# A change to a kernel

A Trainium2 kernel in Tile. Each change is traced through the code before it is run; then its result is given, and at the end why.

## The inputs

From the reference program:

~~~python
D_MODEL = 2048
BATCH = 1
SEQ = 256
DEPTH = 1
DEC_BATCH = 1
DEC_SEQ = 32
PAST_LEN = 128
CHUNK = 64
A_DK = 128
A_DV = 128
A_W = D_MODEL // 2
A_HEADS = A_W // A_DK
B_W = D_MODEL // 2
B_HEADDIM = 64
B_HEADS = B_W // B_HEADDIM
B_GROUPS = 2
B_DSTATE = 128
CONV_W = 4
B_CONV_DIM = B_W + 2 * B_GROUPS * B_DSTATE
C_W = D_MODEL // 2
C_GROUPS = 4
CMLP_CHUNK = 128
N_BRANCH = 3
D_FF = 4 * D_MODEL
IN_SIZES = (A_W, A_W, A_W, A_W, B_W, B_CONV_DIM, B_HEADS, C_W, C_W, N_BRANCH * D_MODEL)
IN_TOTAL = 4 * A_W + B_W + B_CONV_DIM + B_HEADS + 2 * C_W + N_BRANCH * D_MODEL
NORM_EPS = 1e-6
LB_FLOOR = 1e-30
kernel_name = 'hybrid_hgrn2_ssd_gmlp_stream_step'
~~~

The reference program's inputs, by name, type and shape:

~~~text
x_prompt: float32 [1, 256, 2048]
x_sample: float32 [1, 32, 2048]
state_hgrn: float32 [1, 1, 8, 128, 128]
state_ssm: float32 [1, 1, 16, 64, 128]
state_conv: float32 [1, 1, 3, 1536]
c_prompt: float32 [1, 2048]
c_sample: float32 [1, 2048]
norm1_g: float32 [1, 2048]
norm2_g: float32 [1, 2048]
w_mod: float32 [1, 2048, 12288]
b_mod: float32 [1, 12288]
w_in: float32 [1, 2048, 14864]
hgrn_lb: float32 [1, 1024]
hgrn_onorm_g: float32 [1, 1024]
ssm_conv_w: float32 [1, 4, 1536]
ssm_conv_b: float32 [1, 1536]
ssm_dt_bias: float32 [1, 16]
ssm_a_log: float32 [1, 16]
ssm_d: float32 [1, 16]
ssm_onorm_g: float32 [1, 1024]
cmlp_ln_g: float32 [1, 1024]
cmlp_ln_b: float32 [1, 1024]
cmlp_ws: float32 [1, 4, 128, 128]
cmlp_bs: float32 [1, 4, 128]
w_branch: float32 [1, 3072, 2048]
w_out: float32 [1, 2048, 2048]
w_up: float32 [1, 2048, 8192]
w_down: float32 [1, 8192, 2048]
final_g: float32 [2048]
~~~

## The kernel

This version passes the check below.

~~~python
from contextlib import ExitStack
from itertools import chain
import concourse.bass as bass
import concourse.tile as tile
from concourse import mybir
from concourse.masks import make_identity
from concourse._compat import with_exitstack
F32 = mybir.dt.float32
F32R = mybir.dt.float32r
U8 = mybir.dt.uint8
AF = mybir.ActivationFunctionType
ALU = mybir.AluOpType
PSUM = bass.MemoryType.PSUM
P = 128
D = 2048
NB = D // P
SEQ, DEC = 256, 32
T = SEQ + DEC
TX = T + 2
CH = ((0, 128), (128, 128), (256, 32))
SEGS = ((0, SEQ, 0), (SEQ, DEC, 1))
AH = 8
BH, BP, BG = 16, 64, 2
CVB = 12
DFF = 8192
EPS = 1e-6
LN2_50 = 34.657359027997264
COL_Q, COL_F, COL_I, COL_G = 0, 1024, 2048, 3072
COL_Z, COL_XBC, COL_DT = 4096, 5120, 6656
COL_U, COL_V, COL_GATE = 6672, 7696, 8720
@with_exitstack
def tile_step(ctx, tc, io, outs):
    nc = tc.nc
    V, S, G, TE = nc.vector, nc.scalar, nc.gpsimd, nc.tensor
    const = ctx.enter_context(tc.tile_pool(name="const", bufs=1))
    wpool = ctx.enter_context(tc.tile_pool(name="wpool", bufs=3))
    hpool = ctx.enter_context(tc.tile_pool(name="hpool", bufs=3 * NB))
    pmain = ctx.enter_context(tc.tile_pool(name="pmain", bufs=4, space=PSUM))
    paux = ctx.enter_context(tc.tile_pool(name="paux", bufs=2, space=PSUM))
    PRIO = 2500
    MTAG = ("raw", 5)
    MOD_PARTS = (2, 4, 3, 5)
    RA, RB, RC = 0.46, 0.46, 0.25
    MODR = 1.5
    RAW, WHI, WLO = 5, 3, 3
    EVB = 6
    EVP = 1500
    uid = [0]
    def nm(s):
        uid[0] += 1
        return f"{s}_{uid[0]}"
    def aux():
        return paux.tile([P, 512], F32, tag="aux", name=nm("aux"))
    mctx = ctx.enter_context(ExitStack())
    mconst = mctx.enter_context(tc.tile_pool(name="mconst", bufs=1))
    blk = mctx.enter_context(tc.tile_pool(name="blk", bufs=33))
    tmp = mctx.enter_context(tc.tile_pool(name="tmp", bufs=8))
    sml = mctx.enter_context(tc.tile_pool(name="sml", bufs=2))
    def bt(name, n=T):
        return blk.tile([P, n], F32, tag="blk", name=nm(name))
    def ht(name, dt=F32R):
        return hpool.tile([P, TX], dt, tag="h", name=nm(name))
    def tt(name, n=T):
        return tmp.tile([P, n], F32, tag="tmp", name=nm(name), padded_shape=[P, 296])
    def et(name):
        return tmp.tile([P, T], F32, tag="ev", name=nm(name), padded_shape=[P, 296], bufs=EVB)
    def t3(name):
        return blk.tile([P, 3, P], F32, tag="t3", name=nm(name), bufs=12)
    def t1(name):
        return sml.tile([P, P], F32, tag="t1", name=nm(name), bufs=6)
    ident = const.tile([P, P], F32, name="ident")
    make_identity(nc, ident)
    ones = const.tile([P, P], F32, name="ones")
    G.memset(ones, 1.0)
    eps_c = const.tile([P, 1], F32, name="eps_c")
    G.memset(eps_c, EPS)
    triu = const.tile([P, P], F32, name="triu")
    G.affine_select(out=triu, in_=ones, pattern=[[1, P]], compare_op=ALU.is_ge,
                    fill=0.0, base=0, channel_multiplier=-1)
    rst = const.tile([P, TX], F32, name="rst")
    G.memset(rst, 1.0)
    for c0, _ in CH:
        G.memset(rst[:, c0:c0 + 1], 0.0)
    selm = const.tile([P, 2], F32, name="selm")
    V.tensor_copy(out=selm, in_=ident[:, 0:2])
    for q in range(1, 4):
        V.tensor_add(out=selm, in0=selm, in1=ident[:, 32 * q:32 * q + 2])
    lv_masks = {}
    def level_mask(pool, L):
        m = t1("lvm")
        if L == 1:
            V.tensor_copy(out=m, in_=ident)
        else:
            h = L // 2
            n = P // L
            G.memset(m, 1.0)
            if n > 1:
                G.affine_select(out=m, in_=m, pattern=[[-L, n], [0, L]], compare_op=ALU.is_ge,
                                fill=0.0, base=0, channel_multiplier=1)
            G.affine_select(out=m, in_=m, pattern=[[L, n], [0, L]] if n > 1 else [[0, L]], compare_op=ALU.is_ge,
                            fill=0.0, base=h - 1, channel_multiplier=-1)
            G.affine_select(out=m, in_=m, pattern=[[0, n], [1, L]] if n > 1 else [[1, L]], compare_op=ALU.is_ge,
                            fill=0.0, base=-h, channel_multiplier=0)
        mu = pool.tile([P, P], U8, name=f"lvm{L}")
        V.tensor_copy(out=mu, in_=m)
        lv_masks[L] = mu
    crow = t1("crow")[0:32]
    with tc.high_priority(offset=2 * PRIO):
        nc.sync.dma_start(out=crow[0:16], in_=io["c_prompt"].rearrange("o (k p) -> (o k) p", p=P))
        nc.sync.dma_start(out=crow[16:32], in_=io["c_sample"].rearrange("o (k p) -> (o k) p", p=P))
    cT = const.tile([P, NB, 32], F32, name="cT")
    V.memset(cT, 0.0)
    with tc.high_priority(offset=2 * PRIO):
        ps = aux()
        TE.transpose(ps[:, 0:32], crow, ident[0:32, 0:32])
        S.activation(out=cT[:, :, 0:2].rearrange("p k s -> p s k"),
                     in_=ps[:, 0:32].rearrange("p (s k) -> p s k", s=2), func=AF.Silu)
    xrow = {}
    def load_x(engines, small):
        for i in range(6):
            w = min(3, NB - 3 * i) * P
            for c, (t0, n) in enumerate(CH[:2]):
                xrow[c, i] = t3("xt").rearrange("p a b -> p (a b)")[:, 0:w]
                engines[i // 3].dma_start(out=xrow[c, i], in_=io["x_prompt"][0, t0:t0 + n, i * 3 * P:i * 3 * P + w])
        for i in range(8):
            xrow[2, i] = small("xs", 2 * P)[0:DEC]
            G.dma_start(out=xrow[2, i], in_=io["x_sample"][0, :, i * 2 * P:(i + 1) * 2 * P])
    def transpose_x(j):
        ps = aux()
        for c, (t0, n) in enumerate(CH):
            i, k = divmod(j, 2 if c == 2 else 3)
            TE.transpose(ps[:, t0:t0 + n], xrow[c, i][:, k * P:(k + 1) * P], ident[0:n, 0:n])
        return ps
    with tc.high_priority(offset=2 * PRIO):
        load_x((S, nc.sync), bt)
    off = {}
    lists = ([("b_mod", 96), ("norm1_g", 16), ("norm2_g", 16)],
             [("hgrn_lb", 8), ("hgrn_onorm_g", 8), ("ssm_conv_w", 48), ("ssm_conv_b", 12), ("ssm_onorm_g", 8),
              ("cmlp_ln_g", 8), ("cmlp_ln_b", 8), ("final_g", 16)])
    pcols = []
    def load_params(i):
        tot = sum(n for _, n in lists[i])
        rows = t1("prow")[0:tot]
        r = 0
        for name, n in lists[i]:
            ap = io[name]
            if name == "ssm_conv_w":
                src = ap.rearrange("o j (k p) -> (o j k) p", p=P)
            elif name == "final_g":
                src = ap.rearrange("(k p) -> k p", p=P)
            else:
                src = ap.rearrange("o (k p) -> (o k) p", p=P)
            if i:
                G.dma_start(out=rows[r:r + n], in_=src)
            else:
                with tc.high_priority(offset=2 * PRIO):
                    nc.sync.dma_start(out=rows[r:r + n], in_=src)
            off[name] = (i, r)
            r += n
        cols = const.tile([P, tot], F32, name=f"pcol{i}")
        ps = aux()
        TE.transpose(ps[:, 0:tot], rows, ident[0:tot, 0:tot])
        V.tensor_copy(out=cols, in_=ps[:, 0:tot])
        pcols.append(cols)
    load_params(0)
    def par(name, j, n=1):
        i, r = off[name]
        return pcols[i][:, r + j:r + j + n]
    mod = const.tile([P, 6 * NB, 2], F32, name="mod")
    wm = io["w_mod"][0].rearrange("(k p) n -> p k n", p=P)
    def mod_stream(units):
        for u, (c0, w) in enumerate(units):
            ps = paux.tile([P, 512], F32, tag="modps", name=nm("modps"), bufs=2)
            nk = 1024 // w
            for q in range(NB // nk):
                with tc.high_priority(offset=PRIO):
                    raw = wpool.tile([P, nk, w], F32, tag="raw", name=nm("raw"), bufs=RAW)
                    nc.sync.dma_start(out=raw, in_=wm[:, nk * q:nk * (q + 1), c0:c0 + w])
                for i in range(nk):
                    k = nk * q + i
                    cg = k % 4
                    TE.matmul(ps[32 * cg:32 * cg + 32, 0:w], cT[:, k, :], raw[:, i, :],
                              start=k < 4, stop=k >= 12)
                if q == NB // nk - 1:
                    with tc.high_priority(offset=PRIO):
                        sb = wpool.tile([P, 512], F32, tag="modsb", name=nm("modsb"), bufs=1)
                        S.copy(out=sb[:, 0:w], in_=ps[:, 0:w])
                    mod_tail.append((c0 // P, w // P, ps, sb))
                if q == 1:
                    mod_flush()
                yield
        mod_flush()
    def mod_parts(parts):
        for part in parts:
            for half in range(2):
                ps = paux.tile([P, 512], F32, tag="modps", name=nm("modps"), bufs=2)
                c0 = part * D + half * 1024
                for k in range(NB):
                    with tc.high_priority(offset=PRIO):
                        raw = wpool.tile([P, 1024], F32, tag=MTAG[0], name=nm("mraw"), bufs=MTAG[1])
                        nc.sync.dma_start(out=raw, in_=wm[:, k, c0:c0 + 1024])
                    for cg in range(4):
                        TE.matmul(ps[32 * cg:32 * cg + 32, 0:256], cT[:, k, :], raw[:, cg * 256:(cg + 1) * 256],
                                  start=k == 0, stop=k == NB - 1)
                    if k == 1:
                        mod_flush()
                    yield
                with tc.high_priority(offset=PRIO):
                    sb = wpool.tile([P, 256], F32, tag="modsb", name=nm("modsb"), bufs=1)
                    S.copy(out=sb, in_=ps[:, 0:256])
                mod_tail.append((part * NB + half * 8, 0, ps, sb))
        mod_flush()
    mod_tail = []
    def mod_flush():
        while mod_tail:
            j, n, ps, sb = mod_tail.pop()
            if n:
                for b in range(n):
                    TE.matmul(ps[:, 2 * b:2 * b + 2], sb[:, b * P:(b + 1) * P], selm, start=True, stop=True)
                V.tensor_tensor(out=mod[:, j:j + n, :],
                                in0=ps[:, 0:2 * n].rearrange("p (b s) -> p b s", s=2),
                                in1=par("b_mod", j, n).unsqueeze(2).to_broadcast([P, n, 2]), op=ALU.add)
            else:
                for b in range(2):
                    TE.transpose(ps[:, b * P:(b + 1) * P], sb[:, b * P:(b + 1) * P], ident)
                v = ps[:, 0:2 * P].rearrange("p (b g r) -> p g b r", b=2, r=32)
                m = mod[:, j:j + 8, :].rearrange("p (g b) s -> p g b s", b=2)
                V.tensor_tensor(out=m, in0=v[:, :, :, 0:2], op=ALU.add,
                                in1=par("b_mod", j, 8).rearrange("p (g b) -> p g b", b=2).unsqueeze(3)
                                .to_broadcast([P, 4, 2, 2]))
    KG = ((0, 2), (2, 2), (4, 2), (6, 2), (8, 4), (12, 4))
    boot = [(part * D + k0 * P, nk * P) for k0, nk in KG for part in (0, 1)]
    mods = chain(mod_stream(boot), mod_parts(MOD_PARTS))
    mod_count = [0]
    def mod_steps(n):
        for _ in range(n):
            next(mods, None)
            mod_count[0] += 1
    def mod_drain(last):
        todo = 4 * NB + 2 * NB * (MOD_PARTS.index(last) + 1) + 2
        while mod_count[0] < todo:
            mod_steps(1)
    def product(w2d, col0, ncols, ahi, alo, evac, row0=0, n=T):
        evac2 = lambda j0, pts: [evac(j0 + b, p) for b, p in enumerate(pts)]
        nk = len(ahi)
        wv = w2d[row0:row0 + nk * P, :].rearrange("(k p) n -> p k n", p=P)
        for c0 in range(0, ncols, 256):
            product_group(wv, col0 + c0, nk, ahi, alo, evac2, c0 // P, n)
    ticks, mod_rate = [0.0], [RA]
    def product_part(wv, cols, k0, nk, ahi, alo, accs, first):
        with tc.high_priority(offset=PRIO):
            raw = wpool.tile([P, nk, 1024 // nk], F32, tag="raw", name=nm("raw"), bufs=RAW)
            for n, c in enumerate(cols):
                nc.sync.dma_start(out=raw[:, :, n * 256:(n + 1) * 256], in_=wv[:, k0:k0 + nk, c:c + 256])
            whi, wlo = halves(raw)
        pts = [pmain.tile([P, T], F32, tag="mm", name=nm("mm")) for _ in accs]
        for b, pt in enumerate(pts):
            cs = slice(b * P, (b + 1) * P)
            for i in range(nk):
                k = k0 + i
                TE.matmul(pt, whi[:, i, cs], alo[k], start=i == 0, stop=False)
                TE.matmul(pt, whi[:, i, cs], ahi[k], start=False, stop=False)
                TE.matmul(pt, wlo[:, i, cs], ahi[k], start=False, stop=i == nk - 1)
        with tc.high_priority(offset=EVP):
            for acc, pt in zip(accs, pts):
                if first:
                    S.copy(out=acc, in_=pt)
                else:
                    V.tensor_add(out=acc, in0=acc, in1=pt)
    def halves(raw):
        whi = wpool.tile(list(raw.shape), F32R, tag="whi", name=nm("whi"), bufs=WHI)
        wlo = wpool.tile(list(raw.shape), F32R, tag="wlo", name=nm("wlo"), bufs=WLO)
        S.copy(out=whi, in_=raw)
        V.tensor_sub(out=wlo, in0=raw, in1=whi)
        return whi, wlo
    def weights(wv, col, q):
        with tc.high_priority(offset=PRIO):
            raw = wpool.tile([P, 4, 256], F32, tag="raw", name=nm("raw"), bufs=RAW)
            nc.sync.dma_start(out=raw, in_=wv[:, q:q + 4, col:col + 256])
            return halves(raw)
    def product_group(wv, col, nk, ahi, alo, evac, j0, n=T):
        pts = [pmain.tile([P, n], F32, tag="mm", name=nm("mm")) for _ in range(2)]
        for q in range(0, nk, 4):
            whi, wlo = weights(wv, col, q)
            for b in range(2):
                cs = slice(b * P, (b + 1) * P)
                for i in range(4):
                    k = q + i
                    TE.matmul(pts[b], whi[:, i, cs], alo[k], start=k == 0, stop=False)
                    TE.matmul(pts[b], whi[:, i, cs], ahi[k], start=False, stop=False)
                    TE.matmul(pts[b], wlo[:, i, cs], ahi[k], start=False, stop=k == nk - 1)
            ticks[0] += mod_rate[0]
            mod_steps(int(ticks[0]))
            ticks[0] %= 1
        with tc.high_priority(offset=EVP):
            evac(j0, pts)
    rsb = bt("rsb")
    st = sml.tile([P, 3, 10], F32, tag="xst", name="xst", bufs=1)
    V.memset(st, 0.0)
    with tc.high_priority(offset=PRIO):
        for i in range(8):
            for c, src in ((c, xrow.get((c, i))) for c in range(3)):
                if src is not None:
                    n, w = src.shape
                    junk = aux()
                    S.activation(out=junk[0:n, 0:w], in_=src, func=AF.Square, accum_out=st[0:n, c, i:i + 1])
    mod_steps(8)
    V.tensor_reduce(out=st[:, :, 8], in_=st[:, :, 0:8], axis=mybir.AxisListType.X, op=ALU.add)
    S.activation(out=st[:, :, 9], in_=st[:, :, 8], func=AF.Sqrt, scale=1.0 / D, bias=eps_c)
    V.reciprocal(out=st[:, :, 8], in_=st[:, :, 9])
    ps = aux()
    for c, (t0, n) in enumerate(CH):
        TE.matmul(ps[:, t0:t0 + n], st[0:n, c, 8:9].to_broadcast([n, P]), ident[0:n, 0:n],
                  start=True, stop=True)
    V.tensor_copy(out=rsb[:, 0:T], in_=ps[:, 0:T])
    xn = {}
    def make_xn(k0, nk):
        for j in range(k0, k0 + nk):
            ps = transpose_x(j)
            xn[j] = ht("xn", F32)[:, 0:T]
            V.tensor_mul(out=xn[j], in0=ps[:, 0:T], in1=rsb[:, 0:T])
    s1 = const.tile([P, NB, 2], F32, name="s1")
    s2 = const.tile([P, NB, 2], F32, name="s2")
    def mod_scale(dst, name, part, j0, n):
        V.scalar_tensor_tensor(out=dst[:, j0:j0 + n, :], in0=mod[:, part * NB + j0:part * NB + j0 + n, :],
                               scalar=1.0, in1=par(name, j0, n).unsqueeze(2).to_broadcast([P, n, 2]),
                               op0=ALU.add, op1=ALU.mult)
    hhi, hlo = [], []
    def make_h(k0, nk):
        mod_flush()
        mod_scale(s1, "norm1_g", 1, k0, nk)
        for j in range(k0, k0 + nk):
            hf = tt("hf")
            for t0, n, s in SEGS:
                la = S.activation(out=hf[:, t0:t0 + n], in_=xn[j][:, t0:t0 + n], func=AF.Identity,
                             scale=s1[:, j, s:s + 1], bias=mod[:, j, s:s + 1])
            hi, lo = ht("hhi")[:, 0:T], ht("hlo")[:, 0:T]
            V.tensor_copy(out=hi, in_=hf)
            last = V.tensor_sub(out=lo, in0=hf, in1=hi)
            hhi.append(hi)
            hlo.append(lo)
        return last.ins, la.ins
    win = io["w_in"][0]
    wv_in = win.rearrange("(k p) n -> p k n", p=P)
    lbt = mconst.tile([P, 6, AH], F32, name="lbt")
    lb, lnlb, ln1m, om, cdf = (lbt[:, i] for i in range(5))
    def setup_a():
        for L in (128, 64, 32, 16, 8, 4, 2, 1):
            level_mask(const, L)
        tq = lbt[:, 5]
        V.tensor_sub(out=tq, in0=par("hgrn_lb", 0, AH), in1=par("hgrn_lb", 0, AH))
        S.activation(out=tq, in_=tq, func=AF.Exp)
        V.reciprocal(out=lb, in_=tq)
        V.tensor_mul(out=tq, in0=tq, in1=lb)
        V.tensor_sub(out=lb, in0=tq, in1=tq)
        V.tensor_scalar(out=tq, in0=lb, scalar1=1e-30, scalar2=float(2.0 ** 50), op0=ALU.max, op1=ALU.mult)
        S.activation(out=lnlb, in_=tq, func=AF.Ln)
        V.tensor_scalar_add(out=lnlb, in0=lnlb, scalar1=-LN2_50)
        V.tensor_scalar(out=om, in0=lb, scalar1=-1.0, scalar2=1.0, op0=ALU.mult, op1=ALU.add)
        S.activation(out=ln1m, in_=om, func=AF.Ln)
        V.tensor_sub(out=cdf, in0=ln1m, in1=lnlb)
    bA, kA, qA, gA, vA = {}, {}, {}, {}, {}
    def evac_f(h0, pts):
        hs = range(len(pts))
        az, l1, sp = ([et(x) for _ in pts] for x in ("az", "l1", "sp"))
        for i in hs:
            S.activation(out=az[i], in_=pts[i], func=AF.Abs)
        ld = tc.keep_in_program_order(S.preload_act_table_set("natural_log_exp_and_others"))
        with tc.issue_after(ld.ins):
            for i in hs:
                S.activation(out=az[i], in_=az[i], func=AF.Exp, scale=-1.0)
            for i in hs:
                S.activation(out=l1[i], in_=az[i], func=AF.Ln, bias=1.0)
                V.scalar_tensor_tensor(out=sp[i], in0=pts[i], scalar=0.0, in1=l1[i], op0=ALU.max, op1=ALU.add)
                V.scalar_tensor_tensor(out=l1[i], in0=pts[i], scalar=0.0, in1=l1[i], op0=ALU.min, op1=ALU.subtract)
            for i in hs:
                h, ls, dd = h0 + i, l1[i], az[i]
                S.activation(out=dd, in_=ls, func=AF.Abs, bias=cdf[:, h:h + 1])
                S.activation(out=dd, in_=dd, func=AF.Exp, scale=-1.0)
                S.activation(out=dd, in_=dd, func=AF.Ln, bias=1.0)
                kA[h] = bt("kA")
                S.activation(out=kA[h], in_=sp[i], func=AF.Exp, scale=-1.0, bias=ln1m[:, h:h + 1])
                V.tensor_scalar(out=ls, in0=ls, scalar1=ln1m[:, h:h + 1], scalar2=lnlb[:, h:h + 1],
                                op0=ALU.add, op1=ALU.max)
                V.tensor_add(out=ls, in0=ls, in1=dd)
                bA[h] = bt("bA")
                V.tensor_tensor_scan(out=bA[h], data0=rst[:, 0:T], data1=ls, initial=0.0, op0=ALU.mult, op1=ALU.add)
    def to_tokens(dst, src):
        pt = aux()
        for c, (t0, n) in enumerate(CH):
            TE.transpose(pt[0:n, c * P:(c + 1) * P], src[:, t0:t0 + n], ident)
        S.copy(out=dst[:, 0:2], in_=pt[:, 0:2 * P].rearrange("p (c f) -> p c f", c=2))
        V.tensor_copy(out=dst[0:DEC, 2], in_=pt[0:DEC, 2 * P:3 * P])
    def evac_i(h, ps):
        iv = et("iv")
        S.copy(out=iv, in_=ps)
        vA[h] = t3("vA")
        to_tokens(vA[h], iv)
    def evac_q(h, ps):
        qA[h] = bt("qA")
        S.activation(out=qA[h], in_=ps, func=AF.Silu)
    def evac_g(h, ps):
        gA[h] = bt("gA")
        S.activation(out=gA[h], in_=ps, func=AF.Silu)
    oA = {}
    def mixer_a(h):
        q, k, b = qA[h], kA[h], bA[h]
        att = tt("att")
        G.memset(att, 0.0)
        for L in (1, 2, 4, 8, 16, 32, 64, 128):
            W = T if L <= 32 else SEQ
            if L > 1:
                n, hf = W // L, L // 2
                v3 = lambda a: a[:, 0:W].rearrange("p (n l) -> p n l", l=L)
                br = v3(b)[:, :, hf - 1:hf].to_broadcast([P, n, hf])
                z = tt("z")
                zv = v3(z)
                V.tensor_tensor(out=zv[:, :, 0:hf], in0=br, in1=v3(b)[:, :, 0:hf], op=ALU.subtract)
                V.tensor_tensor(out=zv[:, :, hf:L], in0=v3(b)[:, :, hf:L], in1=br, op=ALU.subtract)
                S.activation(out=z[:, 0:W], in_=z[:, 0:W], func=AF.Exp)
                V.tensor_tensor(out=zv[:, :, 0:hf], in0=zv[:, :, 0:hf], in1=v3(k)[:, :, 0:hf], op=ALU.mult)
                V.tensor_tensor(out=zv[:, :, hf:L], in0=zv[:, :, hf:L], in1=v3(q)[:, :, hf:L], op=ALU.mult)
                zl, zr = z, z
            else:
                zl, zr = k, q
            pa = aux()
            for c, (t0, m) in enumerate(CH):
                if t0 < W:
                    TE.matmul(pa[0:m, t0:t0 + m], zl[:, t0:t0 + m], zr[:, t0:t0 + m], start=True, stop=True)
            mk = lv_masks[L]
            V.copy_predicated(out=att[:, 0:SEQ].rearrange("p (c t) -> p c t", t=P),
                              mask=mk.unsqueeze(1).to_broadcast([P, 2, P]),
                              data=pa[:, 0:SEQ].rearrange("p (c t) -> p c t", t=P))
            if W == T:
                V.copy_predicated(out=att[0:DEC, SEQ:T], mask=mk[0:DEC, 0:DEC], data=pa[0:DEC, SEQ:T])
        eb = tt("eb")
        S.activation(out=eb[:, 128:T], in_=b[:, 128:T], func=AF.Exp)
        qe = tt("qe")
        V.tensor_mul(out=qe[:, 128:T], in0=eb[:, 128:T], in1=q[:, 128:T])
        kd = tt("kd")
        for c, (t0, n) in enumerate(CH):
            S.activation(out=kd[:, t0:t0 + n], in_=b[:, t0:t0 + n], func=AF.Exp, scale=-1.0,
                         bias=b[:, t0 + n - 1:t0 + n])
        V.tensor_mul(out=kd, in0=kd, in1=k)
        kt = t3("kt")
        to_tokens(kt, kd)
        sA = t1("sA")
        G.dma_start(out=sA, in_=io["state_hgrn"][0, 0, h])
        pst = aux()
        for c, (t0, n) in enumerate(CH):
            TE.matmul(pst[:, c * P:(c + 1) * P], kt[0:n, c], vA[h][0:n, c], start=True, stop=True)
        st = [t1("stA") for _ in range(3)]
        V.tensor_copy(out=st[0], in_=pst[:, 0:P])
        V.scalar_tensor_tensor(out=st[1], in0=st[0], scalar=eb[:, 255:256], in1=pst[:, P:2 * P],
                               op0=ALU.mult, op1=ALU.add)
        V.scalar_tensor_tensor(out=st[2], in0=sA, scalar=eb[:, 287:288], in1=pst[:, 2 * P:3 * P],
                               op0=ALU.mult, op1=ALU.add)
        G.dma_start(out=outs[2][0, 0, h], in_=st[1])
        G.dma_start(out=outs[5][0, 0, h], in_=st[2])
        po = aux()
        for c, (t0, n) in enumerate(CH):
            TE.matmul(po[:, t0:t0 + n], vA[h][0:n, c], att[0:n, t0:t0 + n], start=True, stop=c == 0)
            if c:
                TE.matmul(po[:, t0:t0 + n], st[0] if c == 1 else sA, qe[:, t0:t0 + n], start=False, stop=True)
        sq = tt("sq")
        S.activation(out=sq, in_=po[:, 0:T], func=AF.Square)
        r = inv_rms(sq, 1.0 / P)
        oA[h] = q
        V.scalar_tensor_tensor(out=oA[h], in0=po[:, 0:T], scalar=par("hgrn_onorm_g", h), in1=r[:, 0:T],
                               op0=ALU.mult, op1=ALU.mult)
        V.tensor_mul(out=oA[h], in0=oA[h], in1=gA[h])
    def inv_rms(sq, scale):
        pq = aux()
        TE.matmul(pq[:, 0:T], ones, sq[:, 0:T], start=True, stop=True)
        r = tt("rms")
        S.activation(out=r[:, 0:T], in_=pq[:, 0:T], func=AF.Sqrt, scale=scale, bias=eps_c)
        V.reciprocal(out=r[:, 0:T], in_=r[:, 0:T])
        return r
    each = lambda ev: (lambda j0, pts: [ev(j0 + b, p) for b, p in enumerate(pts)])
    def split_y(ys):
        his, los = [], []
        for j in range(8):
            hi, lo = ht("yhi")[:, 0:T], ht("ylo")[:, 0:T]
            S.copy(out=hi, in_=ys[j])
            V.tensor_sub(out=lo, in0=ys[j], in1=hi)
            his.append(hi)
            los.append(lo)
        return his, los
    HX = T + 6
    xbc = {}
    cstT = mconst.tile([P, 36], F32, name="cstT")
    def setup_conv():
        cst = sml.tile([36, P], F32, tag="cst", name="cst", bufs=1)
        G.dma_start(out=cst, in_=io["state_conv"][0, 0].rearrange("t (k p) -> (t k) p", p=P))
        ps = aux()
        TE.transpose(ps[:, 0:36], cst, ident[0:36, 0:36])
        V.tensor_copy(out=cstT, in_=ps[:, 0:36])
    cnew = mconst.tile([P, 2, 3, CVB], F32, name="cnew")
    def evac_xbc(j, ps):
        xp = tmp.tile([P, HX], F32, tag="ev", name=nm("xp"), padded_shape=[P, 296], bufs=EVB)
        G.memset(xp[:, 0:3], 0.0)
        S.copy(out=xp[:, 3:3 + SEQ], in_=ps[:, 0:SEQ])
        G.tensor_copy(out=xp[:, 259:262], in_=cstT.rearrange("p (t k) -> p t k", k=CVB)[:, :, j])
        S.copy(out=xp[:, 262:HX], in_=ps[:, SEQ:T])
        G.tensor_copy(out=cnew[:, 0, :, j], in_=xp[:, 256:259])
        G.tensor_copy(out=cnew[:, 1, :, j], in_=xp[:, 291:294])
        cv = tmp.tile([P, 291], F32, tag="ev", name=nm("cv"), padded_shape=[P, 296], bufs=EVB)
        V.tensor_scalar(out=cv, in0=xp[:, 0:291], scalar1=par("ssm_conv_w", j), scalar2=par("ssm_conv_b", j),
                        op0=ALU.mult, op1=ALU.add)
        for i in range(1, 4):
            V.scalar_tensor_tensor(out=cv, in0=xp[:, i:i + 291], scalar=par("ssm_conv_w", i * CVB + j), in1=cv,
                                   op0=ALU.mult, op1=ALU.add)
        xbc[j] = bt("xbc")
        S.activation(out=xbc[j][:, 0:SEQ], in_=cv[:, 0:SEQ], func=AF.Silu)
        S.activation(out=xbc[j][:, SEQ:T], in_=cv[:, 259:291], func=AF.Silu)
    zB = {}
    def evac_z(j, ps):
        zB[j] = bt("zB")
        S.activation(out=zB[j], in_=ps, func=AF.Silu)
    def pair_rows(out, j, rows):
        for a in range(2):
            TE.matmul(out[a * BP:(a + 1) * BP], ident[0:BH, 2 * j + a:2 * j + a + 1].to_broadcast([BH, BP]), rows,
                      start=True, stop=True)
    dtc = mconst.tile([BH, 4], F32, name="dtc")
    dcol = mconst.tile([P, BH // 2], F32, name="dcol")
    def setup_dt():
        with nc.allow_non_contiguous_dma("16 values each"):
            G.dma_start(out=dtc[:, 0:1], in_=io["ssm_dt_bias"].rearrange("o h -> h o"))
            G.dma_start(out=dtc[:, 1:2], in_=io["ssm_a_log"].rearrange("o h -> h o"))
            G.dma_start(out=dtc[:, 2:3], in_=io["ssm_d"].rearrange("o h -> h o"))
        S.activation(out=dtc[:, 3:4], in_=dtc[:, 1:2], func=AF.Exp)
        V.tensor_scalar_mul(out=dtc[:, 3:4], in0=dtc[:, 3:4], scalar1=-1.0)
        ps = aux()
        for j in range(BH // 2):
            pair_rows(ps[:, j:j + 1], j, dtc[:, 2:3])
        V.tensor_copy(out=dcol, in_=ps[:, 0:BH // 2])
    dts = {}
    def do_dt():
        wdt = tmp.tile([P, NB, BH], F32, tag="tmp", name="wdt")
        with nc.allow_non_contiguous_dma("16 columns"):
            G.dma_start(out=wdt, in_=win[:, COL_DT:COL_DT + BH].rearrange("(k p) n -> p k n", p=P))
        wh = tmp.tile([P, NB, BH], F32R, tag="tmp", name="wdth")
        wl = tmp.tile([P, NB, BH], F32R, tag="tmp", name="wdtl")
        S.copy(out=wh, in_=wdt)
        V.tensor_sub(out=wl, in0=wdt, in1=wh)
        ps = aux()
        for k in range(NB):
            TE.matmul(ps[0:BH, 0:T], wh[:, k], hlo[k], start=k == 0, stop=False)
            TE.matmul(ps[0:BH, 0:T], wh[:, k], hhi[k], start=False, stop=False)
            TE.matmul(ps[0:BH, 0:T], wl[:, k], hhi[k], start=False, stop=k == NB - 1)
        z, l1, dt, dd = (tt(x)[0:BH, :] for x in ("zdt", "ldt", "dt", "ddt"))
        ac, ea = (mconst.tile([BH, T], F32, name=x) for x in ("acum", "eacum"))
        S.activation(out=z, in_=ps[0:BH, 0:T], func=AF.Identity, bias=dtc[:, 0:1])
        S.activation(out=l1, in_=z, func=AF.Abs)
        S.activation(out=l1, in_=l1, func=AF.Exp, scale=-1.0)
        S.activation(out=l1, in_=l1, func=AF.Ln, bias=1.0)
        V.scalar_tensor_tensor(out=dt, in0=z, scalar=0.0, in1=l1, op0=ALU.max, op1=ALU.add)
        V.tensor_scalar_mul(out=l1, in0=dt, scalar1=dtc[:, 3:4])
        V.tensor_tensor_scan(out=ac, data0=rst[0:BH, 0:T], data1=l1, initial=0.0, op0=ALU.mult, op1=ALU.add)
        for c, (t0, n) in enumerate(CH):
            S.activation(out=dd[:, t0:t0 + n], in_=ac[:, t0:t0 + n], func=AF.Exp, scale=-1.0,
                         bias=ac[:, t0 + n - 1:t0 + n])
        V.tensor_mul(out=dd, in0=dd, in1=dt)
        S.activation(out=ea[:, 128:T], in_=ac[:, 128:T], func=AF.Exp)
        pt = aux()
        for c, (t0, n) in enumerate(CH):
            for i, a in enumerate((dt, ac, dd)):
                o = (c * 3 + i) * BH
                TE.transpose(pt[0:n, o:o + BH], a[:, t0:t0 + n], ident[0:BH, 0:BH])
        tkm = mconst.tile([P, 3, 3, BH], F32, name="tkm")
        V.tensor_copy(out=tkm[:, 0:2], in_=pt[:, 0:6 * BH].rearrange("p (c i h) -> p c i h", c=2, i=3))
        V.tensor_copy(out=tkm[0:DEC, 2], in_=pt[0:DEC, 6 * BH:9 * BH].rearrange("p (i h) -> p i h", i=3))
        eal = mconst.tile([P, 2, BH], F32, name="eal")
        dg = mconst.tile([BH, 2, BH], F32, name="dg")
        for i, col in enumerate((255, 287)):
            V.tensor_scalar_mul(out=dg[:, i], in0=ident[0:BH, 0:BH], scalar1=ea[:, col:col + 1])
        pe = aux()
        TE.matmul(pe[:, 0:2 * BH], ones[0:BH, :], dg.rearrange("p i h -> p (i h)"), start=True, stop=True)
        V.tensor_copy(out=eal, in_=pe[:, 0:2 * BH].rearrange("p (i h) -> p i h", i=2))
        dts.update(ac=ac, ea=ea, tkm=tkm, eal=eal)
    ssB = {}
    cbB, btB = {}, {}
    def mixer_b_cb(g):
        Bf, Cf = xbc[8 + g], xbc[10 + g]
        pc = aux()
        for c, (t0, n) in enumerate(CH):
            TE.matmul(pc[0:n, t0:t0 + n], Bf[:, t0:t0 + n], Cf[:, t0:t0 + n], start=True, stop=True)
        cb = cbB[g] = bt("cb")
        V.tensor_tensor(out=cb[:, 0:SEQ].rearrange("p (c t) -> p c t", t=P),
                        in0=pc[:, 0:SEQ].rearrange("p (c t) -> p c t", t=P),
                        in1=triu.unsqueeze(1).to_broadcast([P, 2, P]), op=ALU.mult)
        V.tensor_tensor(out=cb[0:DEC, SEQ:T], in0=pc[0:DEC, SEQ:T], in1=triu[0:DEC, 0:DEC], op=ALU.mult)
        btB[g] = t3("btk")
        to_tokens(btB[g], Bf)
    def mixer_b(j):
        g = j // 4
        ac, ea, tkm, eal = (dts[n] for n in ("ac", "ea", "tkm", "eal"))
        Cf, cb, btk = xbc[10 + g], cbB[g], btB[g]
        ssm_rows = lambda ap: ap[0, 0].rearrange("(j a) p n -> j (a p) n", a=2)[j]
        sin = t1("sin")
        G.dma_start(out=sin, in_=ssm_rows(io["state_ssm"]))
        pi = aux()
        TE.transpose(pi[:, 0:P], sin, ident)
        snT = t1("snT")
        S.copy(out=snT, in_=pi[:, 0:P])
        px = aux()
        xdt, xdd, st = t3("xdt"), t3("xdd"), t3("stB")
        for c, (t0, n) in enumerate(CH):
            TE.transpose(px[0:n, c * P:(c + 1) * P], xbc[j][:, t0:t0 + n], ident)
        for i, dst in ((0, xdt), (2, xdd)):
            h2 = lambda a: a.rearrange("p c (h d) -> p c h d", d=BP)
            V.tensor_tensor(out=h2(dst[:, 0:2]), in0=h2(px[:, 0:256].rearrange("p (c f) -> p c f", c=2)),
                            in1=tkm[:, 0:2, i, 2 * j:2 * j + 2].unsqueeze(3).to_broadcast([P, 2, 2, BP]), op=ALU.mult)
            V.tensor_tensor(out=h2(dst[0:DEC, 2:3]), in0=h2(px[0:DEC, 256:384].rearrange("p (c f) -> p c f", c=1)),
                            in1=tkm[0:DEC, 2:3, i, 2 * j:2 * j + 2].unsqueeze(3).to_broadcast([DEC, 1, 2, BP]),
                            op=ALU.mult)
        pn = aux()
        for c, (t0, n) in enumerate(CH):
            TE.matmul(pn[:, c * P:(c + 1) * P], btk[0:n, c], xdd[0:n, c], start=True, stop=True)
        S.copy(out=st[:, 0], in_=pn[:, 0:P])
        for c in (1, 2):
            src = st[:, 0] if c == 1 else snT
            V.tensor_tensor(out=st[:, c].rearrange("p (h d) -> p h d", d=BP),
                            in0=src.rearrange("p (h d) -> p h d", d=BP),
                            in1=eal[:, c - 1, 2 * j:2 * j + 2].unsqueeze(2).to_broadcast([P, 2, BP]), op=ALU.mult)
        V.tensor_add(out=st[:, 1:3], in0=st[:, 1:3], in1=pn[:, P:3 * P].rearrange("p (c n) -> p c n", c=2))
        pf = aux()
        for i in range(2):
            TE.transpose(pf[:, i * P:(i + 1) * P], st[:, 1 + i], ident)
        so = [t1("so") for _ in range(2)]
        for i, o in ((0, 3), (1, 6)):
            S.copy(out=so[i], in_=pf[:, i * P:(i + 1) * P])
            G.dma_start(out=ssm_rows(outs[o]), in_=so[i])
        py = aux()
        for a in range(2):
            hh = 2 * j + a
            pa = aux()
            TE.matmul(pa[:, 0:T], ident[0:BH, hh:hh + 1].to_broadcast([BH, P]), ac, start=True, stop=True)
            m = tt("m")
            for c, (t0, n) in enumerate(CH):
                V.tensor_scalar(out=m[0:n, t0:t0 + n], in0=pa[0:n, t0:t0 + n],
                                scalar1=tkm[0:n, c, 1, hh:hh + 1], scalar2=0.0, op0=ALU.subtract, op1=ALU.min)
            for n, t0, w in ((P, 0, SEQ), (DEC, SEQ, DEC)):
                S.activation(out=m[0:n, t0:t0 + w], in_=m[0:n, t0:t0 + w], func=AF.Exp)
                V.tensor_mul(out=m[0:n, t0:t0 + w], in0=m[0:n, t0:t0 + w], in1=cb[0:n, t0:t0 + w])
            for c, (t0, n) in enumerate(CH):
                TE.matmul(py[a * BP:(a + 1) * BP, t0:t0 + n], xdt[0:n, c, a * BP:(a + 1) * BP], m[0:n, t0:t0 + n],
                          start=True, stop=True)
        po = aux()
        TE.matmul(po[:, 0:P], st[:, 0], Cf[:, 128:256], start=True, stop=True)
        TE.matmul(po[:, P:160], snT, Cf[:, 256:T], start=True, stop=True)
        pair_rows(po[:, 160:320], j, ea[:, 128:T])
        e2 = tt("e2")
        S.copy(out=e2[:, 0:160], in_=po[:, 160:320])
        V.tensor_mul(out=e2[:, 0:160], in0=e2[:, 0:160], in1=po[:, 0:160])
        y = xbc[j]
        V.scalar_tensor_tensor(out=y, in0=y, scalar=dcol[:, j:j + 1], in1=py[:, 0:T], op0=ALU.mult, op1=ALU.add)
        V.tensor_add(out=y[:, 128:T], in0=y[:, 128:T], in1=e2[:, 0:160])
        V.tensor_mul(out=y, in0=y, in1=zB[j])
        sq = tt("sq")
        S.activation(out=sq, in_=y, func=AF.Square)
        if j % 4 == 0:
            ssB[g] = bt("ssB")
            G.tensor_copy(out=ssB[g], in_=sq[:, 0:T])
        else:
            G.tensor_add(out=ssB[g], in0=ssB[g], in1=sq[:, 0:T])
        if j % 4 == 3:
            r = inv_rms(ssB[g], 1.0 / 512)
            for i in range(4 * g, 4 * g + 4):
                V.scalar_tensor_tensor(out=xbc[i], in0=xbc[i], scalar=par("ssm_onorm_g", i), in1=r[:, 0:T],
                                       op0=ALU.mult, op1=ALU.mult)
    merged, mhi, mlo = {}, {}, {}
    G0 = 8
    sg0 = {}
    def evac_gate0(j, ps):
        sg0[j] = ps
        S.activation(out=sg0[j], in_=ps, func=AF.Sigmoid)
    def branch(kk, first, y, last=False):
        yhi, ylo = split_y(y)
        wv_b = io["w_branch"][0][kk * 1024:(kk + 1) * 1024, :].rearrange("(k p) n -> p k n", p=P)
        sg = sg0 if first else {}
        def evac_gate(j, ps):
            sg[j] = et("sg")
            S.activation(out=sg[j], in_=ps, func=AF.Sigmoid)
        def evac_y(j, ps):
            if first:
                merged[j] = sg[j] if j < G0 else bt("mrg")
                V.tensor_mul(out=merged[j], in0=sg[j], in1=ps)
            else:
                V.tensor_mul(out=sg[j], in0=sg[j], in1=ps)
                V.tensor_add(out=merged[j], in0=merged[j], in1=sg[j])
                if last:
                    mhi[j] = blk.tile([P, T], F32R, tag="blk", name=nm("mhi"))
                    S.copy(out=mhi[j], in_=merged[j])
                    mlo[j] = blk.tile([P, T], F32R, tag="blk", name=nm("mlo"))
                    V.tensor_sub(out=mlo[j], in0=merged[j], in1=mhi[j])
        for j0 in range(0, NB, 2):
            if j0 not in sg:
                product_group(wv_in, COL_GATE + kk * D + j0 * P, NB, hhi, hlo, each(evac_gate), j0)
            product_group(wv_b, j0 * P, 8, yhi, ylo, each(evac_y), j0)
            yield
    def steps(gen, n):
        for _ in range(n):
            next(gen, None)
    wsT = mconst.tile([P, 4, P], F32, name="wsT")
    bsb = mconst.tile([P, 4, P], F32, name="bsb")
    def setup_c():
        wsr = [t1("wsr") for _ in range(4)]
        for g in range(4):
            G.dma_start(out=wsr[g], in_=io["cmlp_ws"][0, g])
        ps = aux()
        for g in range(4):
            TE.transpose(ps[:, g * P:(g + 1) * P], wsr[g], ident)
        V.tensor_copy(out=wsT, in_=ps.rearrange("p (g t) -> p g t", t=P))
        G.affine_select(out=wsT, in_=wsT, pattern=[[0, 4], [1, P]], compare_op=ALU.is_ge, fill=0.0,
                        base=0, channel_multiplier=-1)
        G.dma_start(out=bsb, in_=io["cmlp_bs"][0].partition_broadcast(P))
    vC, uC = {}, {}
    mean = {}
    def evac_v(j, ps):
        vC[j] = ps
        S.activation(out=vC[j], in_=ps, func=AF.Gelu)
        if j == 0:
            mean["s"] = bt("sumC")
            G.tensor_copy(out=mean["s"], in_=vC[j])
        else:
            G.tensor_add(out=mean["s"], in0=mean["s"], in1=vC[j])
    def evac_u(j, ps):
        uC[j] = ps
        S.activation(out=uC[j], in_=ps, func=AF.Gelu)
    def mixer_c():
        pm = aux()
        TE.matmul(pm[:, 0:T], ones, mean["s"], start=True, stop=True)
        mu = bt("mu")
        S.activation(out=mu, in_=pm[:, 0:T], func=AF.Copy, scale=1.0 / 1024)
        ss = bt("ssC")
        for j in range(8):
            V.tensor_sub(out=vC[j], in0=vC[j], in1=mu)
            sq = ss if j == 0 else tt("sq")
            S.activation(out=sq[:, 0:T], in_=vC[j], func=AF.Square)
            if j:
                G.tensor_add(out=ss, in0=ss, in1=sq[:, 0:T])
        rs = inv_rms(ss, 1.0 / 1024)
        vt = []
        for j in range(8):
            V.tensor_mul(out=vC[j], in0=vC[j], in1=rs[:, 0:T])
            V.tensor_scalar(out=vC[j], in0=vC[j], scalar1=par("cmlp_ln_g", j), scalar2=par("cmlp_ln_b", j),
                            op0=ALU.mult, op1=ALU.add)
            vt.append(t3("vtC"))
            to_tokens(vt[j], vC[j])
            G.dma_start(out=outs[8][0, 0, :, j * P:(j + 1) * P], in_=vt[j][0:DEC, 2])
        return vt
    def finish_c(j, vt):
        g = j // 2
        pm = aux()
        for c, (t0, n) in enumerate(CH):
            TE.matmul(pm[:, t0:t0 + n], vt[j][0:n, c], wsT[0:n, g, 0:n], start=True, stop=True)
        y = tt("yC")
        V.tensor_tensor(out=y[:, 0:SEQ].rearrange("p (c t) -> p c t", t=P),
                        in0=pm[:, 0:SEQ].rearrange("p (c t) -> p c t", t=P),
                        in1=bsb[:, g:g + 1, :].to_broadcast([P, 2, P]), op=ALU.add)
        V.tensor_add(out=y[:, SEQ:T], in0=pm[:, SEQ:T], in1=bsb[:, g, 0:DEC])
        V.tensor_mul(out=uC[j], in0=uC[j], in1=y)
    part = ([(COL_V, j, each(evac_v)) for j in range(0, 8, 2)] + [(COL_U, j, each(evac_u)) for j in range(0, 8, 2)]
            + [(COL_XBC, j, each(evac_xbc)) for j in range(8, CVB, 2)]
            + [(COL_GATE + 2 * D, j, each(evac_gate0)) for j in range(0, G0, 2)])
    accs = [[bt("acc") for _ in range(2)] for _ in part]
    make_xn(*KG[0])
    last = make_h(*KG[0])
    make_xn(*KG[1])
    need = [sum(2 * NB * n // 8 for _, n in KG[:i + 1]) for i in range(len(KG))]
    done, made, e = need[0], 1, 0.0
    for g, (k0, nk) in enumerate(KG):
        if g == 3:
            with tc.issue_after(last[0]), tc.issue_after(last[1]):
                load_params(1)
                setup_conv()
                setup_c()
                setup_dt()
                setup_a()
        m = 4 // nk
        for n in range(0, len(part), m):
            e += MODR if done < need[-1] + 2 else RA
            while e >= 1 or (n == 0 and made <= g and done < need[made]):
                mod_steps(1)
                done += 1
                e -= 1
            while made < len(KG) and (done >= need[made] + 2 or n == 0 and made <= g):
                last = make_h(*KG[made])
                made += 1
                if made < len(KG):
                    make_xn(*KG[made])
            es = part[n:n + m]
            product_part(wv_in, [c0 + j * P for c0, j, _ in es], k0, nk, hhi, hlo,
                         [a for acc in accs[n:n + m] for a in acc], g == 0)
            if g == len(KG) - 1:
                with tc.high_priority(offset=EVP):
                    for (c0, j, ev), acc in zip(es, accs[n:n + m]):
                        ev(j, acc)
    do_dt()
    vt = mixer_c()
    for j in range(8):
        finish_c(j, vt)
    mixer_b_cb(0)
    mixer_b_cb(1)
    bC = branch(2, True, uC)
    for h in range(0, AH, 2):
        product_group(wv_in, COL_F + h * P, NB, hhi, hlo, evac_f, h)
        product_group(wv_in, COL_I + h * P, NB, hhi, hlo, each(evac_i), h)
        product_group(wv_in, COL_Q + h * P, NB, hhi, hlo, each(evac_q), h)
        product_group(wv_in, COL_G + h * P, NB, hhi, hlo, each(evac_g), h)
        mixer_a(h)
        mixer_a(h + 1)
        steps(bC, 2)
    bA_ = None
    mod_rate[0] = RB
    for j in range(0, 8, 2):
        product_group(wv_in, COL_XBC + j * P, NB, hhi, hlo, each(evac_xbc), j)
        product_group(wv_in, COL_Z + j * P, NB, hhi, hlo, each(evac_z), j)
        mixer_b(j)
        mixer_b(j + 1)
        if bA_ is None:
            bA_ = branch(0, False, oA)
        steps(bA_, 2)
    ps = aux()
    TE.transpose(ps[0:72, 0:P], cnew.rearrange("p s t k -> p (s t k)"), ident)
    cno = sml.tile([72, P], F32, tag="cno", name="cno", bufs=1)
    V.tensor_copy(out=cno, in_=ps[0:72, 0:P])
    G.dma_start(out=outs[4][0, 0].rearrange("t (k p) -> (t k) p", p=P), in_=cno[0:36])
    G.dma_start(out=outs[7][0, 0].rearrange("t (k p) -> (t k) p", p=P), in_=cno[36:72])
    load_x((nc.sync, nc.sync), tt)
    steps(branch(1, False, xbc, True), 8)
    mod_drain(3)
    x1, h2hi, h2lo = [], [], []
    mod_scale(s2, "norm2_g", 4, 0, NB)
    def evac_out(j, ps):
        hi, lo = ht("h2hi"), ht("h2lo")
        for t0, n, s in SEGS:
            V.scalar_tensor_tensor(out=x1[j][:, t0:t0 + n], in0=ps[:, t0:t0 + n],
                                   scalar=mod[:, 2 * NB + j, s:s + 1], in1=x1[j][:, t0:t0 + n],
                                   op0=ALU.mult, op1=ALU.add)
        for t0, n, s in SEGS:
            S.activation(out=hi[:, t0:t0 + n], in_=x1[j][:, t0:t0 + n], func=AF.Copy, scale=s2[:, j, s:s + 1])
        for t0, n, s in SEGS:
            V.scalar_tensor_tensor(out=lo[:, t0:t0 + n], in0=x1[j][:, t0:t0 + n], scalar=s2[:, j, s:s + 1],
                                   in1=hi[:, t0:t0 + n], op0=ALU.mult, op1=ALU.subtract)
        V.tensor_copy(out=hi[:, T:TX], in_=mod[:, 3 * NB + j])
        V.tensor_sub(out=lo[:, T:TX], in0=mod[:, 3 * NB + j], in1=hi[:, T:TX])
        h2hi.append(hi)
        h2lo.append(lo)
        if j == 0:
            S.activation(out=rst[:, 0:T], in_=x1[j], func=AF.Square)
        else:
            sq = et("sq")
            S.activation(out=sq, in_=x1[j], func=AF.Square)
            (V if j > NB - 4 else G).tensor_add(out=rst[:, 0:T], in0=rst[:, 0:T], in1=sq)
    wv_out = io["w_out"][0].rearrange("(k p) n -> p k n", p=P)
    for j in range(0, NB, 2):
        for i in (j, j + 1):
            x1.append(ht("x1", F32)[:, 0:T])
            S.copy(out=x1[i], in_=transpose_x(i)[:, 0:T])
        product_group(wv_out, j * P, NB, mhi, mlo, each(evac_out), j)
    mod_rate[0] = RC
    mctx.close()
    npool = ctx.enter_context(tc.tile_pool(name="npool", bufs=4))
    def nt(name):
        return npool.tile([P, T], F32, tag="nt", name=nm(name), padded_shape=[P, TX], bufs=8)
    def x_tile(name):
        return npool.tile([P, T], F32, tag="x", name=nm(name), bufs=NB)
    def rms2():
        ps = aux()
        TE.matmul(ps[:, 0:T], ones, rst[:, 0:T], start=True, stop=True)
        S.activation(out=rst[:, 0:T], in_=ps[:, 0:T], func=AF.Sqrt, scale=1.0 / D, bias=eps_c)
        V.reciprocal(out=rst[:, 0:T], in_=rst[:, 0:T])
    wup, wdn = io["w_up"][0], io["w_down"][0]
    NS = DFF // D
    yacc = {}
    fin, turned = {}, {}
    stage = [npool.tile([P, 3, 512], F32, name=f"stage{q}", bufs=1) for q in range(4)]
    def final(j):
        sq = nt("sqf")
        S.activation(out=sq, in_=x1[j], func=AF.Square)
        if j == 0 or j >= NB - 2:
            fin[j] = sq
        else:
            (V if j > NB - 6 else G).tensor_add(out=fin[0], in0=fin[0], in1=sq)
        V.tensor_scalar_mul(out=x1[j], in0=x1[j], scalar1=par("final_g", j))
    def turn(j):
        pt = turned[j] = aux()
        for c, (t0, n) in enumerate(CH):
            TE.transpose(pt[0:n, c * P:(c + 1) * P], x1[j][:, t0:t0 + n], ident)
        if j < NB - 2:
            st = stage[j // 4][:, :, (j % 4) * P:(j % 4 + 1) * P]
            S.copy(out=st[:, 0:2], in_=pt[:, 0:SEQ].rearrange("p (c f) -> p c f", c=2))
            V.tensor_copy(out=st[0:DEC, 2], in_=pt[0:DEC, SEQ:3 * P])
    for sl in range(NS):
        uhi, ulo = {}, {}
        def evac_up(j, ps):
            if sl == 0 and j == 0:
                rms2()
            r = npool.tile([P, TX], F32, tag="nt", name=nm("r"), bufs=8)
            V.tensor_mul(out=r, in0=ps, in1=rst)
            for t0, n, s in SEGS:
                S.activation(out=r[:, t0:t0 + n], in_=r[:, t0:t0 + n], func=AF.Relu, bias=r[:, T + s:T + s + 1])
            r = r[:, 0:T]
            V.tensor_mul(out=r, in0=r, in1=r)
            uhi[j] = npool.tile([P, T], F32R, tag="u", name=nm("uhi"), bufs=36)
            ulo[j] = npool.tile([P, T], F32R, tag="u", name=nm("ulo"), bufs=36)
            S.copy(out=uhi[j], in_=r)
            V.tensor_sub(out=ulo[j], in0=r, in1=uhi[j])
        def evac_dn(j, ps):
            if sl == 0:
                yacc[j] = x_tile("yacc")
                V.tensor_copy(out=yacc[j], in_=ps)
                return
            y = ps
            if sl < NS - 1:
                y = yacc[j]
                V.tensor_add(out=y, in0=y, in1=ps)
            if sl >= NS - 2:
                for t0, n, s in SEGS:
                    V.scalar_tensor_tensor(out=x1[j][:, t0:t0 + n], in0=y[:, t0:t0 + n],
                                           scalar=mod[:, 5 * NB + j, s:s + 1], in1=x1[j][:, t0:t0 + n],
                                           op0=ALU.mult, op1=ALU.add)
            if sl == NS - 1:
                final(j)
                if j % 2 and j > 2:
                    turn(j - 3)
                    turn(j - 2)
        product(wup, sl * D, D, h2hi, h2lo, evac_up, n=TX)
        product(wdn, 0, D, [uhi[j] for j in range(NB)], [ulo[j] for j in range(NB)], evac_dn, row0=sl * D)
    pr = paux.tile([P, 512], F32, tag="modps", name="pr", bufs=2)
    parts = [0, NB - 2, NB - 1]
    for c, (t0, n) in enumerate(CH):
        for j in parts:
            TE.matmul(pr[0:n, c:c + 1], fin[j][:, t0:t0 + n], ones[:, 0:1], start=j == 0, stop=j == NB - 1)
    turn(NB - 2)
    turn(NB - 1)
    rc = npool.tile([P, 3], F32, name="rc", bufs=1)
    V.memset(rc, 1.0)
    S.activation(out=rc[:, 0:2], in_=pr[:, 0:2], func=AF.Sqrt, scale=1.0 / D, bias=eps_c)
    S.activation(out=rc[0:DEC, 2:3], in_=pr[0:DEC, 2:3], func=AF.Sqrt, scale=1.0 / D, bias=eps_c[0:DEC])
    V.reciprocal(out=rc, in_=rc)
    for q in range(4):
        for c, (t0, n) in enumerate(CH):
            w = 2 * P if q == 3 else 4 * P
            todo = [(stage[q][0:n, c, 0:w], stage[q][0:n, c, 0:w])]
            if q == 3:
                todo += [(stage[q][0:n, c, (j % 4) * P:(j % 4 + 1) * P], turned[j][0:n, c * P:(c + 1) * P])
                         for j in parts[1:]]
            for i, (o, x) in enumerate(todo):
                if c == 1 or i == 1:
                    S.activation(out=o, in_=x, func=AF.Copy, scale=rc[0:n, c:c + 1])
                else:
                    V.tensor_scalar_mul(out=o, in0=x, scalar1=rc[0:n, c:c + 1])
        fs = slice(q * 512, (q + 1) * 512)
        nc.sync.dma_start(out=outs[0][0, :, fs].rearrange("(c p) f -> p c f", p=P), in_=stage[q][:, 0:2])
        nc.sync.dma_start(out=outs[1][0, :, fs], in_=stage[q][0:DEC, 2])
_INS = ["x_prompt", "x_sample", "state_hgrn", "state_ssm", "state_conv", "c_prompt", "c_sample",
        "norm1_g", "norm2_g", "w_mod", "b_mod", "w_in", "hgrn_lb", "hgrn_onorm_g", "ssm_conv_w",
        "ssm_conv_b", "ssm_dt_bias", "ssm_a_log", "ssm_d", "ssm_onorm_g", "cmlp_ln_g", "cmlp_ln_b",
        "cmlp_ws", "cmlp_bs", "w_branch", "w_out", "w_up", "w_down", "final_g"]
_OUTS = [(1, 256, 2048), (1, 32, 2048), (1, 1, 8, 128, 128), (1, 1, 16, 64, 128), (1, 1, 3, 1536),
         (1, 1, 8, 128, 128), (1, 1, 16, 64, 128), (1, 1, 3, 1536), (1, 1, 32, 1024)]
def kernel(**inputs):
    import numpy as _np
    import concourse.bacc as _bacc
    import concourse.tile as _tile
    from concourse import mybir as _mybir
    from concourse.bass_utils import run_bass_kernel_spmd as _run
    nc = _bacc.Bacc("TRN2", target_bir_lowering=False, num_devices=1)
    arrays, io, outs = {}, {}, []
    for name in _INS:
        a = _np.ascontiguousarray(inputs[name])
        arrays[f"in_{name}_dram"] = a
        io[name] = nc.dram_tensor(f"in_{name}_dram", a.shape, _mybir.dt.from_np(a.dtype), kind="ExternalInput").ap()
    for i, shape in enumerate(_OUTS):
        outs.append(nc.dram_tensor(f"out_{i}_dram", shape, _mybir.dt.float32, kind="ExternalOutput").ap())
    with _tile.TileContext(nc) as tc:
        tile_step(tc, io, outs)
    r = _run(nc, [arrays], core_ids=[0])
    return tuple(r.results[0][f"out_{i}_dram"] for i in range(len(_OUTS)))
~~~

## The check

Each version is built for the chip and then run in the instruction-level simulator with its race detector on. The run must end, and the outputs must be finite and agree with the reference within bounds. A version can fail by a data race, a semaphore race, a deadlock, NaN or inf, wrong values, a read of memory that it has not written, or a refusal by the build. The simulator fills memory that was never written with NaN and refuses most reads of bytes that still belong to an earlier tile. Tile gives a tile its slot at its first write; tiles of one tag take their slots in the order in which the code first writes them, while other ready work may be reordered; a deadlock over slots is found when the kernel is built.

## Change 1, to the kernel above

~~~diff
--- before.py
+++ after.py
@@ -53,7 +53,7 @@
         return paux.tile([P, 512], F32, tag="aux", name=nm("aux"))
     mctx = ctx.enter_context(ExitStack())
     mconst = mctx.enter_context(tc.tile_pool(name="mconst", bufs=1))
-    blk = mctx.enter_context(tc.tile_pool(name="blk", bufs=33))
+    blk = mctx.enter_context(tc.tile_pool(name="blk", bufs=32))
     tmp = mctx.enter_context(tc.tile_pool(name="tmp", bufs=8))
     sml = mctx.enter_context(tc.tile_pool(name="sml", bufs=2))
     def bt(name, n=T):
~~~

### Trace

1. The single hunk sets `blk = ... tile_pool(name="blk", bufs=33)` to `bufs=32`. Tag "t3" has its own `bufs=12`, so only tag "blk" changes: the tiles of `bt(...)`, plus `mhi` and `mlo`. It loses one slot. No index, shape, PSUM bank or operand changes, and SBUF use shrinks. The only question is how many "blk" tiles must be live together.

2. Start-up. `load_x((S, nc.sync), bt)` makes 8 `xs` tiles and `rsb` makes one. `part` has 4+4+2+4 = 14 entries, so `accs` holds 28 tiles, first written at g=0. `make_xn(*KG[0])` and `make_xn(*KG[1])` cover j 0..3 and free xs0 and xs1. At g=0, `done` climbs from 8 to 18 by n=12, so `make_xn(*KG[2])` frees xs2 there. Remaining are xs3..7, `rsb` and 28 accs, which is 34. Does this lock up at 32?

3. Two accs must then wait for xs3 and xs4.
 - xs3 is freed by the transposes of j 6,7. Their `xn` follows `make_h(*KG[2])` in tag "h". That needs mod steps through 24, with `done` reaching 26 at g=1, n=8.
 - The waiting accs hold at most two of the four `pmain` slots, so products rotate through the others. Mod work does not touch "blk".
 - xs4 is freed after `make_h(*KG[3])`, at g=2, n=6 (`done` 35). Products before it need only the free `pmain` slots; the add into acc 27 at g=1 can hold one more.
 
 Work continues and the waits resolve, so this is a delay and not a cycle.

4. Group g=5. `rsb` and all `xs` are gone. `sumC` gives 29, and the four `xbc[8..11]` replace their accs, with a peak of 30. In `mixer_c`, `mu` and `ssC` bring the count to at most 31. Afterwards uC 8, sg0 8, Cf 2 and cb 2 make 20, once `vC` and Bf are released.

5. The h loop. Each pair adds kA 2, bA 2, qA 2 and gA 2, and keeps only oA 2.
 - h=0: 28. `split_y(uC)` then frees 8.
 - h=4: its steps add four `mrg`.
 - h=6: merged 12 + Cf/cb 4 + oA 6 + 8 = 30.
 
 The loop ends with merged 16, Cf/cb 4 and oA 8, or 28. This closes with room.

6. The XBC loop, j=0. `evac_xbc` gives 30 and `evac_z` 32. `mixer_b(0)` then makes `ssB`: is that a 33rd? `V.tensor_mul(out=y, in0=y, in1=zB[j])` is the last use of zB[0] and feeds `sq`, which `G.tensor_copy(out=ssB[g], in_=sq[:, 0:T])` reads. zB[0] can therefore go first, leaving exactly 32. No tile needed for that multiply is behind `ssB` in the tag, so it closes. After `split_y(oA)` the count falls to 23. Later pairs stay lower, and the loop ends with merged 16 and xbc 8.

7. Last branch, `branch(1, False, xbc, True)`. `split_y` moves xbc into "h" tiles, which frees those 8 and leaves merged 16. For each j, `evac_y` writes `mhi[j]` by `S.copy(out=mhi[j], in_=merged[j])`, then `mlo[j]` by `V.tensor_sub(out=mlo[j], in0=merged[j], in1=mhi[j])`. merged[j] is released only after that subtraction.
 - j=0: 16 merged + mhi + mlo = 18, then 17.
 - j=7: merged 9 + 14 earlier halves + 2 = 25, then 24.
 - j=14: merged 2 + 28 + 2 = 32, then 31.
 - j=15: merged 1 + 30 = 31. `mhi[15]` makes 32 and `mlo[15]` makes 33.

8. Can any of the 32 be released before `mlo[15]` is written? merged[15] is an input of that very subtraction. The other 31 are mhi[0..15] and mlo[0..14], read by `product_group(wv_out, j * P, NB, mhi, mlo, each(evac_out), j)` for j = 0, 2, .. 14. Every group reads every k. Each group accumulates over k=0..15, and the first already needs `alo[15]`, which is `mlo[15]`. Later groups read the same early halves and need `pmain` slots freed by the evacuation of finished groups. So no half completes all its reads without `mlo[15]`. Reordering cannot help, because each of the 32 is either an input of the subtraction or waits on its result.

9. Weighing: the start-up shortage and the exact fit at `ssB` both resolve. The `mlo[15]` write waits for a slot that only its own completion can free. That holds on every schedule, and the old 33 equals the count exactly. The forecast is a slot deadlock, found while the kernel is built, before any value is computed.

Verdict before the run: it deadlocks (chance of passing: 3 in 100).

### Result

The version deadlocked.

~~~text
DeadlockException: Deadlock detected!
Tile mlo_2262_13434 (needed by I-13435, InstTensorTensor from kernel.py::696) is waiting for a slot of tag 'blk' of pool 'blk' (bufs=32); all of that tag's slots are held by mhi_2039_11897, mhi_2041_11903, mhi_2070_12115, mhi_2072_12121, mhi_2103_12339, mhi_2105_12345, mhi_2133_12551, mhi_2135_12557, mhi_2164_12769, mhi_2166_12775, mhi_2195_12987, mhi_2197_12993, mhi_2226_13205, mhi_2228_13211, mhi_2259_13426, mhi_2261_13432, mlo_2040_11899, mlo_2042_11905, mlo_2071_12117, mlo_2073_12123, mlo_2104_12341, mlo_2106_12347, mlo_2134_12553, mlo_2136_12559, mlo_2165_12771, mlo_2167_12777, mlo_2196_1 [cut]
Tile whi_2324_13828 (needed by I-13830, InstTensorCopy from kernel.py::273) is waiting for a slot of tag 'whi' of pool 'wpool' (bufs=3); all of that tag's slots are held by whi_2280_13552, whi_2305_13722, whi_2320_13792.
Tile aux_2314_13777 (needed by I-13778, InstMatmult from kernel.py::132) is waiting for a slot of tag 'aux' of pool 'paux' (bufs=2); all of that tag's slots are held by aux_2288_13605, aux_2290_13611.
Tile mm_2317_13788 (needed by I-13796, InstMatmult from kernel.py::289) is waiting for a slot of tag 'mm' of pool 'pmain' (bufs=4); all of that tag's slots are held by mm_2267_13449, mm_2268_13450, mm_2291_13616, mm_2292_13617.
Tile raw_2352_14028 (needed by I-14029, InstDMACopy from kernel.py::279) is waiting for a slot of tag 'raw' of pool 'wpool' (bufs=5); all of that tag's slots are held by raw_2323_13826, raw_2326_13856, raw_2330_13892, raw_2345_13962, raw_2349_13998.
If the tiles on a line above must be live at the same time, raise bufs= for their tag or give some of them another tag.
  line 979, in kernel: with _tile.TileContext(nc) as tc:
~~~

## Trying a fix

Steps 7 and 8 found this: `mlo_2262` is `mlo[15]`, refused a `blk` slot under `bufs=32`; the holder list is cut. A repair must release `merged[15]` before that write. Summing into the "ev" tile `sg[j]` does so without a new tile.

~~~diff
--- before.py
+++ after.py
@@ -689,10 +689,11 @@
             else:
                 V.tensor_mul(out=sg[j], in0=sg[j], in1=ps)
-                V.tensor_add(out=merged[j], in0=merged[j], in1=sg[j])
+                total = sg[j] if last else merged[j]
+                V.tensor_add(out=total, in0=merged[j], in1=sg[j])
                 if last:
                     mhi[j] = blk.tile([P, T], F32R, tag="blk", name=nm("mhi"))
-                    S.copy(out=mhi[j], in_=merged[j])
+                    S.copy(out=mhi[j], in_=total)
                     mlo[j] = blk.tile([P, T], F32R, tag="blk", name=nm("mlo"))
-                    V.tensor_sub(out=mlo[j], in0=merged[j], in1=mhi[j])
+                    V.tensor_sub(out=mlo[j], in0=total, in1=mhi[j])
         for j0 in range(0, NB, 2):
             if j0 not in sg:
~~~

The add becomes the last use of `merged[j]`, so j=15 needs 30 earlier halves plus two, exactly 32. The sum and its operands are the same, so values should hold. The new risk is that `sg[j]` keeps one of six "ev" slots until `mlo[j]` is written; only two are live per pair, and neither half waits for a later "ev" tile. The exact fit leaves a small doubt, but the case for a pass is strong. Chance of passing: 94 in 100.

The patched version passed the check.

The run confirms that 32 slots suffice once the sum goes into `sg[j]`, and that the outputs hold; the patched version was not run on a chip. It does not prove any spare room. The patch cures the fault for the check and keeps `bufs=32`. It gives up the earlier release of `sg[j]`, whose "ev" slot now stays taken until `mlo[j]` is written. The try says that a repair must release `merged[15]` before the write, but that is one way and not the only one: as the message advises, raising `bufs` or giving some of these tiles another tag with room would also lift the wait.

## Why change 1 failed

The rule that decides the case is that tiles which must be live together need as many slots as there are tiles, and a slot cannot be awaited by the very write that would free it. It follows from the code and from the message's own advice on `bufs=`. Before the change, `bufs=33` on `blk` protected these lines with exactly the count.

On a chip. The build stops while the instructions are being ordered, so no program exists and nothing reaches a chip.

The trace in hindsight. Steps 7 and 8 decided it: the count of 33 and the argument that none of the 32 holders can be released first. Step 8 turns on `merged[15]` being an input of the subtraction. The patched version takes that away, and the pass bears the count out.

Step 4 is one too high at "a peak of 30": `evac_xbc` reads its acc into `xp` before `xbc[j]` is written, so each acc can go first and the count there stays at 29. This does not affect the verdict. The pass with `bufs=32` kept confirms that the start-up shortage and the exact fit of step 6 both resolve.

To carry over. When a pool's `bufs` is lowered, count the tag's tiles wherever the most must be live together, for example where a split's outputs join an input that is still live, and check whether any holder's remaining reads depend on the tile that is waiting.
